# A change to a kernel

A Trainium2 kernel in raw Bass. Each change is traced through the code before it is run; then its result is given, and at the end why.

## The inputs

From the reference program:

~~~python
D_MODEL = 1024
BATCH = 1
SEQ = 512
DEPTH = 1
DEC_BATCH = 8
DEC_SEQ = 1
PAST_LEN = 2048
PAGE_SIZE = 128
HEAD_DIM = 64
HEADS_A = 8
DILATED_CONFIGS = ((128, 1), (512, 4), (2048, 16))
WINDOW_A = 2048
HEADS_B = 8
KV_HEADS_B = 2
GROUP_B = HEADS_B // KV_HEADS_B
WINDOW_B = 128
BLOCK = 128
ROPE_THETA = 10000.0
NORM_EPS = 1e-6
NEG_INF = -1e30
SCALE = HEAD_DIM ** -0.5
WIDTH_A = HEADS_A * HEAD_DIM
WIDTH_B = HEADS_B * HEAD_DIM
KV_WIDTH_B = KV_HEADS_B * HEAD_DIM
IN_WIDTHS = (WIDTH_A, WIDTH_A, WIDTH_A, WIDTH_B, KV_WIDTH_B, KV_WIDTH_B, D_MODEL, D_MODEL)
D_IN = sum(IN_WIDTHS)
SPLIT_POINTS = tuple(int(v) for v in np.cumsum(IN_WIDTHS)[:-1])
N_KEYS = 128
N_EXPERTS = N_KEYS * N_KEYS
PEER_HEADS = 8
PEER_TOPK = 16
PEER_HALF = 128
PEER_QUERY_DIM = 2 * PEER_HALF
PEER_CHUNK = 128
kernel_name = 'hybrid_dilated_swa_peer_step'
_drawn_inputs = setup_inputs
def setup_inputs(seed: int = 0) -> dict:
    key = jax.random.key(seed)
    ks = jax.random.split(key, 20)
    def nrm(k, shape, scale):
        return jax.random.normal(k, shape, jnp.float32) * scale
    win_a = min(WINDOW_A, PAST_LEN)
    win_b = min(WINDOW_B, PAST_LEN)
    return {
        'x_prompt': nrm(ks[0], (BATCH, SEQ, D_MODEL), 1.0),
        'x_sample': nrm(ks[1], (DEC_BATCH, DEC_SEQ, D_MODEL), 1.0),
        'cache_a_k': nrm(ks[2], (DEPTH, DEC_BATCH, win_a, HEADS_A, HEAD_DIM), 1.0),
        'cache_a_v': nrm(ks[3], (DEPTH, DEC_BATCH, win_a, HEADS_A, HEAD_DIM), 1.0),
        'cache_b_k': nrm(ks[4], (DEPTH, DEC_BATCH, win_b, KV_HEADS_B, HEAD_DIM), 1.0),
        'cache_b_v': nrm(ks[5], (DEPTH, DEC_BATCH, win_b, KV_HEADS_B, HEAD_DIM), 1.0),
        'norm_mix': 1.0 + nrm(ks[6], (DEPTH, D_MODEL), 0.1),
        'w_in': nrm(ks[7], (DEPTH, D_MODEL, D_IN), D_MODEL ** -0.5),
        'w_branch_a': nrm(ks[8], (DEPTH, WIDTH_A, D_MODEL), WIDTH_A ** -0.5),
        'w_branch_b': nrm(ks[9], (DEPTH, WIDTH_B, D_MODEL), WIDTH_B ** -0.5),
        'w_out': nrm(ks[10], (DEPTH, D_MODEL, D_MODEL), D_MODEL ** -0.5),
        'sink_b': nrm(ks[11], (DEPTH, HEADS_B), 0.5),
        'norm_ffn': 1.0 + nrm(ks[12], (DEPTH, D_MODEL), 0.1),
        'w_peer_q': nrm(ks[13], (DEPTH, D_MODEL, PEER_HEADS * PEER_QUERY_DIM), D_MODEL ** -0.5),
        'peer_sub_keys': nrm(ks[14], (DEPTH, 2, N_KEYS, PEER_HALF), PEER_HALF ** -0.5),
        'peer_u': nrm(ks[15], (DEPTH, N_EXPERTS, D_MODEL), D_MODEL ** -0.5),
        'peer_v': nrm(ks[16], (DEPTH, N_EXPERTS, D_MODEL), 0.5),
        'norm_final': 1.0 + nrm(ks[17], (D_MODEL,), 0.1),
    }
def setup_inputs(seed=0):
    import zlib
    import numpy as np
    out = dict(_drawn_inputs(seed))
    spreads = {}
    factors = {'sink_b': 7.301}
    for name, (base, spread) in spreads.items():
        noise = np.random.default_rng([zlib.crc32(name.encode()), seed]).standard_normal(out[name].shape)
        drawn = base * np.exp(spread * noise) if base else spread * noise
        out[name] = __import__('jax').numpy.asarray(drawn.astype(out[name].dtype))
    for name, factor in factors.items():
        out[name] = (out[name] * factor).astype(out[name].dtype)
    return out
~~~

## The kernel

This version passes the check below. Parts that the changes do not touch are left out, as marked.

~~~python
import numpy as np
import concourse.bass as bass
from concourse import mybir
from contextlib import ExitStack
P = 128
D = 1024
KO = D // P
SEQ, DEC, PAST = 512, 8, 2048
TILES = SEQ // P
SAMPLE = TILES
ALL = TILES + 1
HD, HA, HB, KVB = 64, 8, 8, 2
NH = HA + HB
WA, WB, WK = HA * HD, HB * HD, KVB * HD
QA, KA, VA, QB, KB, VB = 0, WA, 2 * WA, 3 * WA, 3 * WA + WB, 3 * WA + WB + WK
ZW = 3 * WA + WB + 2 * WK
# ... lines 17 to 20 left out
CHUNK = 512
NK, PH, TOPK = 128, 8, 16
SLOTS = PH * TOPK
# ... lines 24 to 30 left out
QUAD = 4
GATES = 4 * ALL
SLOT0, LAG = 29, 5
G = 2
R = P // G
NHEADS = TILES * PH
UQ = (TILES * SLOTS + DEC) // QUAD
TILE_Q = SLOTS // QUAD
SQ = 124
S0 = SQ * QUAD
RANK = {0: 0, 1: 1, 2: 2, SAMPLE: 3, 3: 4}
def prompt_slot(s):
    return s if s < S0 else s - DEC if s >= S0 + DEC else None
def asked(p):
# ... lines 45 to 50 stand in the diff
LAGS = {"query": 0, "query_out": 0, "score": 1, "score_out": 1, "lists": 3, "sums": 4, "pick": 5, "spread": 6, "weigh": 7, "index": 8}
# ... lines 52 to 58 stand in the diff
    plan = [[] for _ in range(SLOT0 + UQ + LAG + 7)]
    def put(x, *piece):
        plan[x].append(piece)
# ... lines 62 to 96 left out
    for t, (a, b, c, d, e) in {0: (17, 18, 19, 19, 20), 1: (38, 39, 41, 42, 43), 2: (55, 56, 58, 74, 75),
                               SAMPLE: (70, 71, 73, 76, 77), 3: (72, 73, 75, 78, 79)}.items():
        put(a, "branches", t, 0)
        put(b, "branches", t, 1)
        put(c, "merged", t)
# ... lines 102 to 119 stand in the diff
        put(SLOT0 + q + 4, "gelu", n)
        put(SLOT0 + q + 4, "wq", n)
        put(SLOT0 + q + LAG, "turn_w", n)
# ... lines 123 to 127 left out
    for i in range(3):
        put(SLOT0 + SQ + 2 + LAG + 1 + i, "finish", SAMPLE, i)
    return plan
PLAN = layout()
# ... lines 132 to 150 stand in the diff
CHAIN = ("square", "norm", "hidden", "query", "query_out", "score", "score_out", "lists", "sums", "pick")
def beside(x, pieces):
    names = [p[0] for p in pieces]
# ... lines 154 to 156 left out
def other_order(x, pieces, beside):
    if beside == "chain":
        return sorted(pieces, key=lambda p: 0 if p[0] in CHAIN else 1)
    return sorted(pieces, key=lambda p: 3 if beside and p[0] in ATT else 1 if x and p[0] == "gate" else FIRST.get(p[0], 2))
PE_PLAN = [tensor_order(pieces, beside(x, pieces)) for x, pieces in enumerate(PLAN)]
PLAN = [other_order(x, pieces, beside(x, pieces)) for x, pieces in enumerate(PLAN)]
# ... lines 163 to 193 stand in the diff
    f32, u32 = mybir.dt.float32, mybir.dt.uint32
    ALU, ACT, AX = mybir.AluOpType, mybir.ActivationFunctionType, mybir.AxisListType
    q_scratch = nc.dram_tensor("q_scratch", (DEC, WA + WB), f32).ap()
    g_scratch = nc.dram_tensor("g_scratch", (DEC, 2 * D), f32).ap()
    with ExitStack() as ctx:
        def sb(name, shape, dt=f32):
            return ctx.enter_context(nc.sbuf_tensor(name, shape, dt))
        KTW, KBTW = (WA // P) * SEQ, KVB * SEQ
        arena = sb("arena", [P, ALL * ZW + KTW + KBTW])
        GT = sb("GT", [P, ALL, 2 * D])
        WR = sb("WR", [P, 16 * D])
        XS = sb("XS", [P, KO * ALL * P])
        PP = sb("PP", [P, 2 * D])
        GF = sb("GF", [P, 2 * D])
        ident = sb("ident", [P, P])
        skT = sb("skT", [P, 2, NK])
# ... lines 210 to 220 left out
        idG = sb("idG", [P, R])
# ... lines 222 to 235 left out
        Z = arena[:, 0:ALL * ZW].rearrange("p (t n) -> p t n", t=ALL)
# ... lines 237 to 243 left out
        oT_2d = [Z[:, t, 0:D] for t in range(TILES)]
# ... lines 245 to 263 left out
        w_mix = w_ring
        mT = oT + [KD[:, 0:KO * DEC].rearrange("p (k n) -> p k n", k=KO)]
        gate_a = [GT[:, t, 0:D] for t in range(TILES)] + [Z[:, 1, 0:D]]
# ... lines 267 to 276 stand in the diff
        Ssc = XS[:, D + 512:2 * D].rearrange("p (b c n) -> p b c n", b=2, c=2)
        eF = GF[:, 768:768 + SLOTS]
        topv = GF[:, 896:960].rearrange("p (b c k) -> p b c k", b=2, c=2)
# ... lines 280 to 290 stand in the diff
        hss, hstd, hrstd = stats[:, 72:73], stats[:, 73:74], stats[:, 74:75]
        yss, ysum, ystd, yrstd = stats[:, 76:78], stats[:, 78:79], stats[:, 79:80], stats[:, 80:81]
        gsum, grec = stats[:, 82:84], stats[:, 84:86]
        nm_s, den_s, rden_s, es_s = stats[:, 86:88], stats[:, 88:90], stats[:, 92:94], stats[0:64, 94:95]
        epsc = stats[:, 90:91]
        pair = ctx.enter_context(nc.psum_tensor("bank0", [P, 2 * CHUNK], f32))
        bank = [pair[:, 0:CHUNK], pair[:, CHUNK:2 * CHUNK]]
        bank += [ctx.enter_context(nc.psum_tensor(f"bank{i}", [P, CHUNK], f32)) for i in range(2, 8)]
        held = pair[:, :]
        acc = [bank[6:8], bank[2:4]]
        S = {}
        def sem(name):
            S[name] = ctx.enter_context(nc.semaphore(name))
# ... lines 304 to 310 stand in the diff
                  "ystat", "ysum", "ystd", "gexp_in", "gexp", "chosen", "listed", "gated", "y_ready",
                  "id_in", "es_in", "es_out", "es_in_s", "es_out_s", "sg", "swm", "tT", "kd", "eps", "g_out", "ga_in", "gb_in",
                  "eV", "vi", "wS", "sel", "copies_b", "held"):
            sem(n)
        y_out = [sem(f"y_out{t}") for t in range(ALL)]
# ... lines 316 to 322 stand in the diff
        w_in_v = w_in.rearrange("(k p) n -> p k n", p=P)
        w_a_v = w_a.rearrange("(k p) n -> p k n", p=P)
        w_b_v = w_b.rearrange("(k p) n -> p k n", p=P)
        w_o_v = w_o.rearrange("(k p) n -> p k n", p=P)
        w_pq_v = w_pq.rearrange("(k p) n -> p k n", p=P)
# ... lines 328 to 330 left out
        def misc_bank(*item):
            return 4 + MISC[item] % 2
        def filled(eng, *item):
            eng.wait_ge(full[misc_bank(*item)], MISC0 + MISC[item] // 2 + 1)
            return bank[misc_bank(*item)]
        def emptied(eng, *item):
            eng.wait_ge(free[misc_bank(*item)], MISC0 + MISC[item] // 2 + 1)
# ... lines 338 to 344 left out
        def _(sp):
# ... lines 346 to 398 left out
            for t in range(TILES):
                sp.wait_ge(S["rot"], t + 1)
                rows = slice(t * P, (t + 1) * P)
                sp.dma_start(akp[rows, :], Z[:, t, KA:KA + WA]).then_inc(stored[t], 16)
                sp.dma_start(avp[rows, :], Z[:, t, VA:VA + WA]).then_inc(stored[t], 16)
                if t == TILES - 1:
                    sp.dma_start(bkp, Z[:, t, KB:KB + WK]).then_inc(stored[t], 16)
                    sp.dma_start(bvp, Z[:, t, VB:VB + WK]).then_inc(stored[t], 16)
            def branch_weights(batch, c):
# ... lines 408 to 411 left out
                cols = slice(c * CHUNK, (c + 1) * CHUNK)
                sp.dma_start(w_mix[c][:, 0:4, :], w_a_v[:, :, cols]).then_inc(S[f"ab_in{c}"], 16)
                sp.dma_start(w_mix[c][:, 4:8, :], w_b_v[:, :, cols]).then_inc(S[f"ab_in{c}"], 16)
# ... lines 415 to 431 stand in the diff
                present(kv[b % 2], S[f"kv_in{b % 2}"], aks, bks, b)
                sp.dma_start(qbc[b % 2], q_scratch[b, :].partition_broadcast(P)).then_inc(S[f"q_in{b % 2}"], 16)
# ... lines 434 to 438 left out
            def answer(t):
                sp.wait_ge(S["y_ready"], RANK[t] + 1)
                sp.dma_start(y_p[t * P:(t + 1) * P, :], resid[t]).then_inc(y_out[t], 16)
# ... lines 442 to 457 left out
            sp.dma_start(g_scratch, GT[0:DEC, SAMPLE, :]).then_inc(S["g_out"], 16)
            sp.wait_ge(S["sW"], 2)
            sp.dma_start(gffn, g_ffn.partition_broadcast(P)).then_inc(S["gffn_in"], 16)
# ... lines 461 to 515 stand in the diff
            sp.dma_start(y_s, resid[SAMPLE][0:DEC, :]).then_inc(y_out[SAMPLE], 16)
            answer(3)
            for t in range(ALL):
# ... lines 519 to 524 left out
        def _(pool):
            nc.gpsimd.memset(GT[:, SAMPLE, 0:D], 0.0).then_inc(S["x_zero"], 1)
# ... lines 527 to 530 left out
            pool.wait_ge(S["w_in0"], 16)
            for b in range(DEC):
                for src, dst in ((cak, aks), (cav, avs)):
# ... lines 534 to 536 left out
                    nc.gpsimd.dma_start(dst[b, n:PAST - 1, :], src[b, n + 1:PAST, :]).then_inc(S["copies"], 16)
# ... lines 538 to 552 left out
            def fetch_u(s):
                p = prompt_slot(s)
                if s == S0:
                    pool.wait_ge(S["tT"], 1)
# ... lines 557 to 560 left out
                if U_OLD[s] is not None:
                    pool.wait_ge(S["u_used"], U_OLD[s] + 1)
                elif U_AT[s] == 4:
                    pool.wait_ge(S["u_used"], SLOTS)
                elif U_AT[s] == 5:
                    pool.wait_ge(y_out[0], 16)
                elif U_AT[s] == 6:
                    pool.wait_ge(S["held"], 1)
# ... lines 569 to 574 stand in the diff
                if s == 0:
                    filled(pool, "sample_back", 0)
                p = prompt_slot(s)
                if p is not None and p % TOPK == 0:
                    pool.wait_ge(S["vi"], p // TOPK + 1)
                if V_OLD[s] is not None and s % G == 0:
# ... lines 581 to 590 stand in the diff
            for pieces in PLAN:
                for piece in pieces:
                    if piece[0] == "quad":
# ... lines 594 to 601 left out
        def _(act):
# ... lines 603 to 607 left out
            act.wait_ge(S["stat"], ALL)
# ... lines 609 to 623 left out
            def evac(dst, *item, blocks=4, cols=P):
                b = filled(act, *item)
                nc.scalar.activation(dst, b[:, 0:blocks * P].rearrange("p (k n) -> p k n", n=P)[:, :, 0:cols], ACT.Copy)\
                    .then_inc(free[misc_bank(*item)], 1)
# ... lines 628 to 649 left out
            for pieces in PLAN:
                for stage, *at in pieces:
# ... lines 652 to 713 left out
                    elif stage == "sample_turn":
# ... lines 715 to 719 left out
                        last.then_inc(free[misc_bank("sample_turn", 0)], 1)
                    elif stage == "sample_back":
                        act.wait_ge(S["sO"], DEC)
                        nc.scalar.activation(sOb[0:64, :], bank[6][0:64, :], ACT.Copy).then_inc(S["sB"], 1)
                        nc.scalar.activation(sOb[64:P, 3 * P:4 * P], bank[6][64:P, 0:WK], ACT.Copy).then_inc(S["sB"], 1)
# ... lines 725 to 728 left out
                    elif stage == "square":
                        t = at[0]
                        emptied(act, "out", t, 0, 0)
# ... lines 732 to 752 stand in the diff
                        if n >= 2:
                            act.wait_ge(S["listed"], n - 1)
                        evac(Ssc[:, h % 2, :, :], "score", t, h, 0, blocks=2)
# ... lines 756 to 760 left out
                    elif stage == "finish" and at[1] == 0:
                        t = at[0]
                        n, b = (P if t < TILES else DEC), acc[t % 2]
                        act.wait_ge(S["v_used"], (S0 + DEC) // G if t == SAMPLE else (asked(SLOTS * t + SLOTS - 1) + 1) // G)
# ... lines 765 to 773 left out
        def _(pe):
            pe.wait_ge(S["id_in"], 32)
            def transpose_x(m):
                pe.wait_ge(x_in[m], 16)
                for half in range(2):
                    if m:
                        pe.wait_ge(free[half], m)
                    for k in range(4):
                        col = (4 * half + k) * P
# ... lines 783 to 816 left out
            def take(*item):
                i = MISC[item]
                pe.wait_ge(free[4 + i % 2], MISC0 + i // 2)
                return bank[4 + i % 2], full[4 + i % 2]
            def transposes(src, blocks, *item):
                b, landed = take(*item)
                for k in range(blocks):
                    last = nc.tensor.transpose(b[:, k * P:(k + 1) * P], src[:, k * P:(k + 1) * P], ident[:, :])
                last.then_inc(landed, 1)
# ... lines 826 to 843 left out
            def values(t, hd):
# ... lines 845 to 849 left out
                turned, n = turn_at(t, hd)
# ... lines 851 to 871 left out
            def quad(q):
# ... lines 873 to 892 left out
                if t == SAMPLE:
                    pe.wait_ge(S["swm"], 1)
                    for j in range(QUAD):
                        s = QUAD * v + j
                        pe.wait_ge(v_landed[V_AT[s]], 16 * V_FILL[s])
# ... lines 898 to 900 left out
                        if j % G == G - 1:
                            last.then_inc(S["v_used"], 1)
                    return
                pe.wait_ge(S["diag"], p // QUAD + 1)
                for first in range(0, QUAD, G):
                    for j in range(G):
                        s = QUAD * v + first + j
                        pe.wait_ge(v_landed[V_AT[s]], 16 * V_FILL[s])
# ... lines 909 to 915 stand in the diff
            for pieces in PE_PLAN:
                for stage, *at in pieces:
                    if stage == "quad":
                        quad(at[0])
                    elif stage == "gate":
                        c, m = 4 + at[0] // ALL, Z_ORDER[at[0] % ALL]
                        pe.wait_ge(S[f"w_in{c % 2}"], 16 * (c // 2 + 1 + c % 2))
                        b, landed = take("gate", at[0], 0)
# ... lines 924 to 929 left out
                        last.then_inc(landed, 1)
                    elif stage == "gate_sum":
                        c = at[0]
                        emptied(pe, "gate", c * ALL, 0)
                        b, landed = take("gate_sum", c, 0)
                        nc.tensor.matmul(b[0:DEC, :], sel[:, :], GT[:, SAMPLE, c * CHUNK:(c + 1) * CHUNK], start=True, stop=True)\
                            .then_inc(landed, 1)
# ... lines 937 to 965 left out
                    elif stage == "sample_soft":
                        pe.wait_ge(S["qk"], DEC)
                        b, landed = take("sample_soft", 0)
# ... lines 969 to 971 left out
                        b, landed = take("sample_soft", 1)
# ... lines 973 to 977 left out
                    elif stage == "sample_turn":
                        pe.wait_ge(S["sW"], 2)
                        b, landed = take("sample_turn", 0)
# ... lines 981 to 985 left out
                    elif stage == "sample_back":
                        pe.wait_ge(S["sB"], 2)
                        b, landed = take("sample_back", 0)
# ... lines 989 to 992 left out
                    elif stage == "branches":
# ... lines 994 to 1002 left out
                        for br in range(2):
                            b, landed = take("branches", t, c, br)
# ... lines 1005 to 1007 left out
                            last.then_inc(landed, 1)
                    elif stage == "merged":
                        t = at[0]
                        n = P if t < TILES else DEC
                        pe.wait_ge(S["merged"], 2 * MIX_ORDER[t] + 2)
                        for half in range(2):
                            b, landed = take("merged", t, half)
                            for k in range(4):
                                col = (4 * half + k) * P
                                last = nc.tensor.transpose(b[:, k * P:k * P + n], gate_a[t][0:n, col:col + P], ident[0:n, 0:n])
                            last.then_inc(landed, 1)
                    elif stage == "out":
# ... lines 1020 to 1024 left out
                        b, landed = take("out", t, c, 0)
                        for k in range(KO):
                            last = nc.tensor.matmul(b[0:n, :], mT[t][:, k, 0:n], w_mix[c][:, k, :],
                                                    start=(k == 0), stop=(k == KO - 1))
# ... lines 1029 to 1059 stand in the diff
                            b, landed = take("rows", at[0], c)
                            nc.tensor.matmul(b[:, :], ident[0:DEC, at[0]:at[0] + 1].to_broadcast([DEC, P]),
                                             hidden[SAMPLE][0:DEC, c * CHUNK:(c + 1) * CHUNK], start=True, stop=True).then_inc(landed, 1)
                    elif stage == "sample_turn_lists":
                        pe.wait_ge(S["gated"], ALL * PH)
                        for i, src in enumerate((eF, gate_all[:, SAMPLE % 2, :])):
                            b, landed = take("sample_turn_lists", i)
                            nc.tensor.transpose(b[:, 0:P], src, ident[:, :]).then_inc(landed, 1)
        @block.vector
        def _(dve):
# ... lines 1070 to 1077 left out
            for m in range(ALL):
                for half in range(2):
                    dve.wait_ge(full[half], m + 1)
# ... lines 1081 to 1123 left out
            def normalise(t, br):
# ... lines 1125 to 1142 left out
                i, _ = values_at(t, br)
# ... lines 1144 to 1192 left out
            def sample_own():
                b = filled(dve, "sample_back", 0)
                for r in range(2):
                    rows = slice(HD * r, HD * r + HD)
# ... lines 1197 to 1275 left out
            def hold(t):
                for i in range(2):
                    emptied_scores = nth(TILES - 1, NH - 2 + i) + 1
                    dve.wait_ge(free[i], emptied_scores)
                dve.wait_ge(S["u_used"], HELD_FROM[t] * QUAD)
                V_.tensor_copy(held, hidden[t]).then_inc(S["held"], 1)
                dve.wait_ge(S["held"], t)
            def quad(q):
                if q in HELD_FROM.values():
                    hold(q // TILE_Q)
                for j in range(QUAD):
# ... lines 1287 to 1290 left out
                    dve.wait_ge(u_landed[U_AT[s]], 16 * U_FILL[s])
                    p = prompt_slot(s)
                    if p is not None:
                        row = held if q >= HELD_FROM[1] else hidden[q // TILE_Q]
                        V_.scalar_tensor_tensor(u, u, 1.0, row, ALU.mult, ALU.mult,
                                                accum_out=dots[:, p // TOPK % 4, p % TOPK:p % TOPK + 1]).then_inc(S["u_used"], 1)
                    else:
# ... lines 1298 to 1304 stand in the diff
                    dve.wait_ge(S["tT"], 2)
                    dve.wait_ge(S["eps"], 2)
                    V_.tensor_tensor(WM[:, :, :].rearrange("p a b -> p (a b)")[:, 0:64:9], sdots[:, 1, :], gateT[:, :], ALU.mult)\
                        .then_inc(S["swm"], 1)
            def index(t, h):
                n = PH * t + h
                dve.wait_ge(S["eV"], n + 1)
                if t >= 2:
                    dve.wait_ge(S["v_used"], (SLOTS * (t - 2) + TOPK * (h + 1)) // G)
                V_.tensor_copy(eVu[t % 2][:, h * TOPK:(h + 1) * TOPK], eV[:, n % 2, :]).then_inc(S["vi"], 1)
            def weights(n):
# ... lines 1316 to 1318 left out
                V_.tensor_tensor(gelus[:, n % 4, :], gelus[:, n % 4, :], gate_all[:, n // PH % 2, h * TOPK:(h + 1) * TOPK], ALU.mult)\
                    .then_inc(S["w"], 1)
# ... lines 1321 to 1329 stand in the diff
            for pieces in PLAN:
                for stage, *at in pieces:
# ... lines 1332 to 1342 left out
                    elif stage == "turned":
# ... lines 1344 to 1346 left out
                        for c in range(2):
                            V_.tensor_copy(KD.rearrange("p (g c d) -> p g c d", g=KVB, c=2)[:, :, c, :],
                                           Z[:, t, KB:KB + WK].rearrange("p (g d) -> p g d", g=KVB)).then_inc(S["kd"], 1)
# ... lines 1350 to 1380 left out
                        V_.tensor_tensor(ga, ga, gb, ALU.add).then_inc(S["merged"], 1)
                    elif stage == "out":
# ... lines 1383 to 1387 left out
                        V_.tensor_tensor(r, r, b[0:n, :], ALU.add).then_inc(free[misc_bank("out", t, c, 0)], 1)
                    elif stage == "norm":
                        t = at[0]
                        dve.wait_ge(S["hstd"], t + 1)
                        if t == 0:
                            dve.wait_ge(S["gffn_in"], 16)
                        mark(V_.reciprocal(hrstd, hstd))
                        settle()
                        V_.scalar_tensor_tensor(hidden[t], resid[t], hrstd, gffn, ALU.mult, ALU.mult).then_inc(S["hn"], 1)
# ... lines 1397 to 1403 left out
                        weigh(*at)
                    elif stage == "sample_turn_lists":
                        for i, dst in enumerate((idxT, gateT)):
                            b = filled(dve, "sample_turn_lists", i)
                            V_.tensor_copy(dst[:, :], b[:, 0:DEC]).then_inc(S["tT"], 1)
                    elif stage == "finish" and at[1] == 1:
                        t = at[0]
                        n = P if t < TILES else DEC
                        dve.wait_ge(S["ystat"], 2 * RANK[t] + 2)
                        V_.tensor_tensor(ysum[0:n, :], yss[0:n, 0:1], yss[0:n, 1:2], ALU.add).then_inc(S["ysum"], 1)
                    elif stage == "finish" and at[1] == 2:
# ... lines 1415 to 1417 left out
                        if t == 0:
                            dve.wait_ge(S["gfin_in"], 16)
# ... lines 1420 to 1458 left out
def kernel(**inputs):
# ... lines 1460 to 1465 left out
    for name, a in named:
        arrays[f"in_{name}_dram"] = a
        args.append(nc.dram_tensor(f"in_{name}_dram", a.shape, _mybir.dt.from_np(a.dtype), kind="ExternalInput").ap())
    for i, shape in enumerate(_OUTS):
        args.append(nc.dram_tensor(f"out_{i}_dram", shape, _mybir.dt.float32, kind="ExternalOutput").ap())
# ... lines 1471 to 1479 left out
~~~

## The check

Each version is built for the chip and then run in the instruction-level simulator with its race detector on. The run must end, and the outputs must be finite and agree with the reference within bounds. A version can fail by a data race, a semaphore race, a deadlock, NaN or inf, wrong values, a read of memory that it has not written, or a refusal by the build. The simulator fills memory that was never written with NaN and refuses most reads of bytes that still belong to an earlier tile.

## Change 1, to the kernel above

~~~diff
--- before.py
+++ after.py
@@ -45,6 +45,24 @@
     return p if p < S0 else p + DEC
 def asked_q(p):
     return asked(p * QUAD) // QUAD
+JOINT = 2
+COLS = 2 * P + DEC
+LATER = {3: slice(0, P), SAMPLE: slice(P, P + DEC)}
+def block_of(t, h):
+    return (h + (0, PH - 1, PH - 3)[t]) % PH
+def query_buffer(t, h):
+    return 1 if (t, h) == (1, PH - 2) or t == JOINT and h % 2 == 0 else 0
+QUERIES = [(t, h) for t in range(JOINT + 1) for h in range(PH)]
+def query_loads():
+    loads, held, count, user = {}, [None, None], [0, 0], [None, None]
+    for t, h in QUERIES:
+        b = query_buffer(t, h)
+        new = held[b] != block_of(t, h)
+        count[b] += new
+        loads[t, h] = (b, count[b], user[b] if new else None, new)
+        held[b], user[b] = block_of(t, h), (t, h)
+    return loads
+QUERY_LOADS = query_loads()
 HELD_FROM = {t: max(t * TILE_Q, 38) for t in range(1, TILES)}
 LAGS_FIRST = {"query": 0, "query_out": 0, "score": 1, "score_out": 1, "lists": 2, "sums": 3, "pick": 4, "spread": 5, "weigh": 5,
               "index": 6}
@@ -52,7 +70,7 @@
 def head_at(t, h):
     if t == 0:
         return (24, 27, 31, 34, 38, 41, 44, 46)[h]
-    return SLOT0 + {1: 20, 2: 51, 3: 75, SAMPLE: 99}[t] + {1: 4, SAMPLE: 2}.get(t, 3) * h
+    return SLOT0 + {1: 20, 2: 55, 3: 76, SAMPLE: 99}[t] + {1: 4, SAMPLE: 2}.get(t, 3) * h
 def slot_of(i):
     return i if i < 18 else 17 + (i - 17) // 2 if i < 23 else i - 3
 def layout():
@@ -102,18 +120,19 @@
         put(d, "out", t, 0)
         put(e, "out", t, 1)
     for t in range(ALL):
-        x = head_at(t, 0)
-        put(x - 4 if t > 1 else x - 3, "square", t)
-        put(x - 2, "norm", t)
-        put(x - 1, "hidden", t)
+        x = head_at(min(t, JOINT), 0)
+        a, b, c = {0: (3, 2, 1), 1: (3, 2, 1), 2: (8, 7, 6), 3: (4, 3, 2), SAMPLE: (3, 2, 1)}[t]
+        put(x - a, "square", t)
+        put(x - b, "norm", t)
+        put(x - c, "hidden", t)
         for h in range(PH):
             x = head_at(t, h)
             for stage, lag in (LAGS if t else LAGS_FIRST).items():
-                if t == SAMPLE and stage in ("spread", "index"):
+                if t == SAMPLE and stage in ("spread", "index") or t > JOINT and stage in ("query", "query_out"):
                     continue
                 put(x + lag - ((t, h) == (0, 0) and lag >= 2), stage, t, h)
     for b in range(DEC):
-        put(head_at(SAMPLE, PH - 1) + 1 + b, "rows", b)
+        put(head_at(SAMPLE, PH - 1) + 1 + b if b < DEC // 2 else SLOT0 + SQ, "rows", b)
     put(head_at(SAMPLE, PH - 1) + 8, "sample_turn_lists")
     for n in range(NHEADS):
         q = asked_q(4 * n)
@@ -132,19 +151,21 @@
 BIG = ("gate", "branches", "out", "query")
 USES = {"gate": 1, "gate_sum": 1, "turned": 4, "post": 2, "sample_soft": 2, "sample_turn": 1, "sample_back": 1, "branches": 2, "merged": 2, "out": 1,
         "hidden": 2, "query": 1, "score": 1, "rows": 2, "sample_turn_lists": 2}
+def uses_of(piece):
+    return 2 if piece[0] == "query" and piece[1] == JOINT else USES.get(piece[0], 0)
 def tensor_order(pieces, beside):
     head, rest, uses = [], [], 0
     for p in pieces:
-        if p[0] in BIG and uses + USES[p[0]] <= 2 and not any(r[0] in ("turned", "post", "merged", "hidden") for r in pieces):
+        if p[0] in BIG and uses + uses_of(p) <= 2 and not any(r[0] in ("turned", "post", "merged", "hidden") for r in pieces):
             head.append(p)
-            uses += USES[p[0]]
+            uses += uses_of(p)
         else:
             rest.append(p)
     if beside == "chain":
         return sorted(pieces, key=lambda p: 0 if p[0] in CHAIN else 1)
     if beside:
         two = sum(p[0] == "att" for p in rest) == 2
-        rest.sort(key=lambda p: 2 if p[0] == "quad" else 1 if two and p[0] == "att" else 0)
+        rest.sort(key=lambda p: 3 if p[0] == "rows" and p[1] >= DEC // 2 else 2 if p[0] == "quad" else 1 if two and p[0] == "att" else 0)
     return head + rest
 FIRST = {"quad": 0, "gelu": 1, "turn_w": 1, "wq": 2.5, "diag": 1, "index": 1, "square": 1}
 ATT = ("first", "att", "end")
@@ -163,31 +184,28 @@
 MISC = {}
 for _pieces in PE_PLAN:
     for _piece in _pieces:
-        for _j in range(USES.get(_piece[0], 0)):
+        for _j in range(uses_of(_piece)):
             MISC[_piece + (_j,)] = len(MISC)
 MISC0 = 5
 BATCHES = ((0,), (1,), (2, SAMPLE, 3))
 BATCH = {t: i for i, ts in enumerate(BATCHES) for t in ts}
 MIX_ORDER = {t: i for i, t in enumerate((0, 1, 2, SAMPLE, 3))}
-def ring(slots, buffers):
-    where, filled, before, last = [], [], [], {}
+def ring(slots, sizes):
+    order, where, filled, before, last = [], [], [], [], {}
     for s in range(slots):
-        b = buffers(s)
+        if s in sizes:
+            order = list(range(len(order), sizes[s])) + order
+        b = order.pop(0)
+        order.append(b)
         where.append(b)
         before.append(last.get(b))
         filled.append(where.count(b))
         last[b] = s
     return where, filled, before
-UR, VR = 8, 12
-WIDER_U, WIDER_V, WIDEST_V = 44 * QUAD, 56 * QUAD, 80 * QUAD
-def u_buffer(s):
-    return s % 4 if s < WIDER_U else s % 8
-def v_buffer(s):
-    if s < WIDER_V:
-        return s % 8
-    return (s - WIDER_V) % 10 if s < WIDEST_V else (s - WIDEST_V + 10) % 12
-U_AT, U_FILL, U_OLD = ring(TILES * SLOTS + DEC, u_buffer)
-V_AT, V_FILL, V_OLD = ring(TILES * SLOTS + DEC, v_buffer)
+UR, VR = 12, 16
+U_AT, U_FILL, U_OLD = ring(TILES * SLOTS + DEC, {0: 4, 44 * QUAD: 8, 80 * QUAD: UR})
+V_AT, V_FILL, V_OLD = ring(TILES * SLOTS + DEC, {0: 8, 56 * QUAD: 12, 78 * QUAD: VR})
+D_AT, _, D_OLD = ring(TILES * TILE_Q, {0: 4, 60: 6})
 def hybrid_step_kernel(nc, x_p, x_s, cak, cav, cbk, cbv, g_mix, w_in, w_a, w_b, w_o, sink, g_ffn, w_pq, subk,
                        pu, pv, g_fin, masks_d, rope_d, sbias_d, ident_d, iota_d,
                        y_p, y_s, akp, avp, bkp, bvp, aks, avs, bks, bvs):
@@ -267,10 +285,10 @@
         gate_b = [GT[:, t, D:2 * D] for t in range(TILES)] + [Z[:, 2, D:2 * D]]
         hidden, resid = gate_a, gate_b
         w_q0 = GT[:, SAMPLE, :].rearrange("p (k n) -> p k n", k=KO)
-        wide = [WR[:, j * 2 * D:(j + 1) * 2 * D] for j in range(4)] + [arena[:, ALL * ZW:ALL * ZW + 2 * D], PP[:, :]]
-        w_q = [w_q0] + [a.rearrange("p (k n) -> p k n", k=KO) for a in wide]
-        w_q7 = [a.rearrange("p (k n) -> p k n", k=4) for a in (arena[:, ALL * ZW + 2 * D:ALL * ZW + 3 * D],
-                                                               arena[:, SAMPLE * ZW:SAMPLE * ZW + D])]
+        w_q = [w_q0, PP[:, :].rearrange("p (k n) -> p k n", k=KO)]
+        hn_joint = arena[:, ALL * ZW:ALL * ZW + KO * COLS].rearrange("p (k n) -> p k n", k=KO)
+        LQ = COLS - P
+        q_later = WR[:, 0:PH * 2 * LQ].rearrange("p (h c n) -> p h c n", h=PH, c=2)
         gfin, gffn = Z[:, 3, D:2 * D], GF[:, D:2 * D]
         hnT = XS[:, 0:D].rearrange("p (k n) -> p k n", k=KO)
         qpT = XS[:, D:D + 512].rearrange("p (b c n) -> p b c n", b=2, c=2)
@@ -280,11 +298,16 @@
         topi = GF[:, 960:1024].bitcast(u32).rearrange("p (b c k) -> p b c k", b=2, c=2)
         U = [XS[:, (2 + j) * D:(3 + j) * D] for j in range(3)] + [Z[:, 0, 0:D]]
         U += [hidden[0], resid[0], hidden[1], O]
+        U += [PP[:, 0:D], PP[:, D:2 * D]] + [arena[:, ALL * ZW + j * D:ALL * ZW + (j + 1) * D] for j in range(2)]
         V = [WR[:, (8 + j) * D:(9 + j) * D] for j in range(8)]
-        V += [oT_2d[2], oT_2d[3], hidden[2], resid[1]]
-        diag = [Z[:, j // 2, QB + j % 2 * 4 * R:QB + (j % 2 + 1) * 4 * R].rearrange("p (s c) -> p s c", s=4) for j in range(4)]
+        V += [oT_2d[2], oT_2d[3], WR[:, PH * 2 * LQ:PH * 2 * LQ + D], arena[:, SAMPLE * ZW:SAMPLE * ZW + D]]
+        V += [hidden[2], resid[1], GT[:, SAMPLE, 0:D], GT[:, SAMPLE, D:2 * D]]
+        blocks = [Z[:, j // 2, QB + j % 2 * 4 * R:QB + (j % 2 + 1) * 4 * R] for j in range(4)]
+        blocks += [Z[:, t, 2 * D:2 * D + 4 * R] for t in (2, 3)]
+        diag = [a.rearrange("p (s c) -> p s c", s=4) for a in blocks]
         eVu = [Z[:, t, 2 * D:2 * D + SLOTS].bitcast(u32) for t in range(2)]
-        hbc = [WR[:, j * D:(j + 1) * D] for j in range(DEC)]
+        HBC = DEC // 2
+        hbc = [WR[:, (HBC + j) * D:(HBC + j + 1) * D] for j in range(HBC)]
         yjunk = [Z[:, c, VA:VA + CHUNK] for c in range(2)]
         ss, std, rstd = stats[:, 0:5], stats[:, 5:10], stats[:, 10:15]
         nm, den, rden, es = stats[:, 16:32], stats[:, 32:48], stats[:, 48:64], stats[:, 64:72]
@@ -304,7 +327,7 @@
             return S[name]
         full = [sem(f"full{i}") for i in range(8)]
         free = [sem(f"free{i}") for i in range(8)]
-        for n in ("const_in", "w_in0", "w_in1", "ab_in0", "ab_in1", "out_in0", "out_in1", "wq0_in", "gffn_in", "gfin_in",
+        for n in ("const_in", "w_in0", "w_in1", "ab_in0", "ab_in1", "out_in0", "out_in1", "gffn_in", "gfin_in",
                   "x_zero", "copies", "stat", "std", "rstd", "rot", "rot_s", "probs", "pv", "onorm", "merged",
                   "dve", "kvzero", "q_out", "kv_in0", "kv_in1", "q_in0", "q_in1", "v_in0", "v_in1", "v_in2",
                   "qk", "sP", "sE", "sW", "sO", "sB", "sT", "sZ", "hn", "hstat", "hstd", "u_used", "v_used", "gelu", "w", "diag",
@@ -316,7 +339,7 @@
         stored = [sem(f"stored{t}") for t in range(TILES)]
         x_in = [sem(f"x_in{t}") for t in range(ALL)]
         u_landed = [sem(f"u_landed{j}") for j in range(UR)]
-        wq_in = [sem(f"wq_in{h}") for h in range(PH)]
+        wq_in = [sem(f"wq_in{b}") for b in range(2)]
         x_again_in = [sem(f"x_again{t}") for t in range(ALL)]
         v_landed = [sem(f"v_landed{j}") for j in range(VR)]
         block = ctx.enter_context(nc.Block())
@@ -415,17 +438,18 @@
             def out_weights(batch, c):
                 filled(sp, "branches", BATCHES[batch][-1], c, 1)
                 sp.dma_start(w_mix[c], w_o_v[:, :, c * CHUNK:(c + 1) * CHUNK]).then_inc(S[f"out_in{c}"], 16)
-            def query_weights(n):
-                if n:
-                    filled(sp, "query", (n - 1) // PH, (n - 1) % PH, 0)
-                h = n % PH
-                sp.dma_start(w_q0, w_pq_v[:, :, 2 * h * P:(2 * h + 2) * P]).then_inc(S["wq0_in"], 16)
+            def query_weights(t, h):
+                b, _, user, new = QUERY_LOADS[t, h]
+                if not new:
+                    return
+                if user is not None:
+                    filled(sp, "query", *user, 1 if user[0] == JOINT else 0)
+                n = block_of(t, h)
+                sp.dma_start(w_q[b], w_pq_v[:, :, 2 * n * P:(2 * n + 2) * P]).then_inc(wq_in[b], 16)
             def x_again(t):
                 sp.wait_ge(S["merged"], 2 * MIX_ORDER[t] + 2)
                 n = P if t < TILES else DEC
                 sp.dma_start(gate_b[t][0:n, :], x_p[t * P:(t + 1) * P, :] if t < TILES else x_s).then_inc(x_again_in[t], 16)
-            def kept_weights(h):
-                sp.dma_start(w_q[h], w_pq_v[:, :, 2 * h * P:(2 * h + 2) * P]).then_inc(wq_in[h], 16)
             def keys(b):
                 sp.wait_ge(S["qk"], b - 1)
                 past(kv[b % 2], S[f"kv_in{b % 2}"], cak, cbk, b)
@@ -461,55 +485,45 @@
             out_weights(0, 0)
             out_weights(0, 1)
             sp.wait_ge(S["g_out"], 16)
-            query_weights(0)
+            query_weights(0, 0)
             x_again(0)
             branch_weights(1, 0)
             branch_weights(1, 1)
             values(3)
             values(4)
-            query_weights(1)
+            query_weights(0, 1)
             values(5)
             values(6)
-            query_weights(2)
+            query_weights(0, 2)
             values(7)
-            for n in range(3, 6):
-                query_weights(n)
+            for h in range(3, 6):
+                query_weights(0, h)
             out_weights(1, 0)
             out_weights(1, 1)
             x_again(1)
-            query_weights(6)
-            query_weights(7)
+            query_weights(0, 6)
+            query_weights(0, 7)
             branch_weights(2, 0)
             branch_weights(2, 1)
             sp.dma_start(gate_a[SAMPLE][0:DEC, :], g_scratch[:, 0:D]).then_inc(S["ga_in"], 16)
-            query_weights(PH)
-            query_weights(PH + 1)
-            query_weights(PH + 2)
+            for h in range(4):
+                query_weights(1, h)
             x_again(2)
-            query_weights(PH + 3)
-            query_weights(PH + 4)
-            sp.wait_ge(S["onorm"], 2 * TILES - 1)
-            kept_weights(5)
-            filled(sp, "query", 1, 4, 0)
-            kept_weights(0)
+            query_weights(1, 4)
+            query_weights(1, 5)
             sp.wait_ge(S["onorm"], 2 * TILES)
-            kept_weights(6)
-            for half in range(2):
-                sp.dma_start(w_q7[half], w_pq_v[:, 4 * half:4 * half + 4, 14 * P:16 * P]).then_inc(wq_in[7], 16)
+            query_weights(1, 6)
             sp.dma_start(gate_b[SAMPLE][0:DEC, :], g_scratch[:, D:2 * D]).then_inc(S["gb_in"], 16)
             sp.wait_ge(stored[3], 64)
             sp.dma_start(gfin, g_fin.partition_broadcast(P)).then_inc(S["gfin_in"], 16)
+            query_weights(1, 7)
             answer(0)
             x_again(SAMPLE)
             out_weights(2, 0)
             out_weights(2, 1)
             x_again(3)
-            filled(sp, "out", 3, 0, 0)
-            kept_weights(1)
-            kept_weights(2)
-            filled(sp, "out", 3, 1, 0)
-            kept_weights(3)
-            kept_weights(4)
+            for h in range(PH):
+                query_weights(JOINT, h)
             answer(1)
             answer(2)
             sp.wait_ge(S["y_ready"], RANK[SAMPLE] + 1)
@@ -569,6 +583,8 @@
                 elif U_AT[s] == 7:
                     emptied(pool, "post", TILES - 1, 0)
                     emptied(pool, "post", TILES - 1, 1)
+                elif U_AT[s] >= 8:
+                    filled(pool, "query", JOINT, PH - 1, 1)
                 pool.nop(nofuse=True)
                 gather(U[U_AT[s]], pu, expert(s), u_landed[U_AT[s]])
             def fetch_v(s):
@@ -581,10 +597,12 @@
                     pool.wait_ge(S["v_used"], V_OLD[s] // G + 1)
                 elif V_OLD[s] is None and V_AT[s] in (8, 9):
                     filled(pool, "out", (2, 3)[V_AT[s] - 8], 1, 0)
-                elif V_AT[s] == 10 and V_OLD[s] is None:
+                elif V_AT[s] == 12 and V_OLD[s] is None:
                     pool.wait_ge(S["held"], 2)
-                elif V_AT[s] == 11 and V_OLD[s] is None:
+                elif V_AT[s] == 13 and V_OLD[s] is None:
                     pool.wait_ge(y_out[1], 16)
+                elif V_AT[s] >= 14 and V_OLD[s] is None:
+                    filled(pool, "query", JOINT, PH - 1, 1)
                 if s % G == 0:
                     pool.nop(nofuse=True)
                 gather(V[V_AT[s]], pv, expert_v(s), v_landed[V_AT[s]])
@@ -732,21 +750,35 @@
                         emptied(act, "out", t, 1, 0)
                         if t == 1:
                             filled(act, "query", 0, PH - 1, 0)
+                        if t > JOINT:
+                            act.wait_ge(S["hn"], t)
                         nc.scalar.activation(hidden[t] if t >= 2 else XS[:, 0:D], resid[t], ACT.Square, accum_out=hss).then_inc(S["hstat"], 1)
                         act.wait_ge(S["hstat"], t + 1)
                         nc.scalar.activation(hstd, hss, ACT.Sqrt, bias=epsc, scale=1.0 / D).then_inc(S["hstd"], 1)
                     elif stage == "hidden":
-                        evac(hnT[:, 0:4, :], "hidden", at[0], 0)
-                        evac(hnT[:, 4:8, :], "hidden", at[0], 1)
+                        t = at[0]
+                        n = P if t < TILES else DEC
+                        col = {2: 0, 3: P, SAMPLE: 2 * P}.get(t)
+                        dst = hnT if t < JOINT else hn_joint[:, :, col:col + n]
+                        evac(dst[:, 0:4, :], "hidden", t, 0, cols=n)
+                        evac(dst[:, 4:8, :], "hidden", t, 1, cols=n)
                     elif stage == "rows":
-                        filled(act, "query", SAMPLE, PH - 1, 0)
+                        if at[0] >= HBC:
+                            act.wait_ge(S["u_used"], S0 + at[0] - HBC + 1)
                         for c in range(2):
                             b = filled(act, "rows", at[0], c)
-                            nc.scalar.activation(hbc[at[0]][:, c * CHUNK:(c + 1) * CHUNK], b[:, :], ACT.Copy)\
+                            nc.scalar.activation(hbc[at[0] % HBC][:, c * CHUNK:(c + 1) * CHUNK], b[:, :], ACT.Copy)\
                                 .then_inc(free[misc_bank("rows", at[0], c)], 1)
                     elif stage == "query_out":
                         t, h = at
-                        evac(qpT[:, h % 2, :, :], "query", t, h, 0, blocks=2)
+                        if t < JOINT:
+                            evac(qpT[:, h % 2, :, :], "query", t, h, 0, blocks=2)
+                        else:
+                            for c in range(2):
+                                b = filled(act, "query", t, h, c)
+                                nc.scalar.activation(qpT[:, h % 2, c, :], b[:, 0:P], ACT.Copy)
+                                nc.scalar.activation(q_later[:, h, c, :], b[:, P:COLS], ACT.Copy)\
+                                    .then_inc(free[misc_bank("query", t, h, c)], 1)
                     elif stage == "score_out":
                         t, h = at
                         n = PH * t + h
@@ -909,7 +941,7 @@
                     for c in range(2):
                         for j in range(G):
                             s = QUAD * v + first + j
-                            last = nc.tensor.matmul(b[c][R * j:R * j + R, :], diag[p // QUAD % 4][:, s % 4, :],
+                            last = nc.tensor.matmul(b[c][R * j:R * j + R, :], diag[D_AT[p // QUAD]][:, s % 4, :],
                                                     V[V_AT[s]][:, c * CHUNK:(c + 1) * CHUNK],
                                                     start=False, stop=prompt_slot(s) % SLOTS >= SLOTS - G, skip_group_check=True)
                     last.then_inc(S["v_used"], 1)
@@ -1029,31 +1061,41 @@
                         last.then_inc(landed, 1)
                     elif stage == "hidden":
                         t = at[0]
+                        n = P if t < TILES else DEC
                         pe.wait_ge(S["hn"], t + 1)
-                        transposes(hidden[t][:, 0:CHUNK], 4, "hidden", t, 0)
-                        transposes(hidden[t][:, CHUNK:D], 4, "hidden", t, 1)
+                        for half in range(2):
+                            b, landed = take("hidden", t, half)
+                            for k in range(4):
+                                col = (4 * half + k) * P
+                                last = nc.tensor.transpose(b[:, k * P:k * P + n], hidden[t][0:n, col:col + P], ident[0:n, 0:n])
+                            last.then_inc(landed, 1)
                     elif stage == "query":
                         t, h = at
-                        ring = PH * t + h < PH + 5
-                        if ring:
-                            pe.wait_ge(S["wq0_in"], 16 * (PH * t + h + 1))
-                        elif t <= 2:
-                            pe.wait_ge(wq_in[h], 16 if h < PH - 1 else 32)
-                        emptied(pe, "hidden", t, 0)
-                        emptied(pe, "hidden", t, 1)
+                        i, loads, _, _ = QUERY_LOADS[t, h]
+                        pe.wait_ge(wq_in[i], 16 * loads)
+                        for m in (t,) if t < JOINT else (2, 3, SAMPLE):
+                            emptied(pe, "hidden", m, 0)
+                            emptied(pe, "hidden", m, 1)
                         b, landed = take("query", t, h, 0)
                         for c in range(2):
+                            if t == JOINT and c == 1:
+                                b, landed = take("query", t, h, 1)
                             for k in range(KO):
-                                weights = w_q0[:, k, :] if ring else w_q[h][:, k, :] if h < PH - 1 else w_q7[k // 4][:, k % 4, :]
-                                last = nc.tensor.matmul(b[:, c * P:(c + 1) * P], weights[:, c * P:(c + 1) * P], hnT[:, k, :],
+                                out, rows = (b[:, c * P:(c + 1) * P], hnT[:, k, :]) if t < JOINT else (b[:, 0:COLS], hn_joint[:, k, :])
+                                last = nc.tensor.matmul(out, w_q[i][:, k, c * P:(c + 1) * P], rows,
                                                         start=(k == 0), stop=(k == KO - 1))
-                        last.then_inc(landed, 1)
+                            if t == JOINT or c == 1:
+                                last.then_inc(landed, 1)
                     elif stage == "score":
                         t, h = at
-                        emptied(pe, "query", t, h, 0)
+                        n = P if t < TILES else DEC
+                        emptied(pe, "query", min(t, JOINT), h, 0)
+                        if t >= JOINT:
+                            emptied(pe, "query", JOINT, h, 1)
                         b, landed = take("score", t, h, 0)
                         for c in range(2):
-                            last = nc.tensor.matmul(b[:, c * P:(c + 1) * P], qpT[:, h % 2, c, :], skT[:, c, :], start=True, stop=True)
+                            q = qpT[:, h % 2, c, :] if t <= JOINT else q_later[:, h, c, LATER[t]]
+                            last = nc.tensor.matmul(b[0:n, c * P:(c + 1) * P], q, skT[:, c, :], start=True, stop=True)
                         last.then_inc(landed, 1)
                     elif stage == "rows":
                         for c in range(2):
@@ -1298,7 +1340,7 @@
                         b = s - S0
                         emptied(dve, "rows", b, 0)
                         emptied(dve, "rows", b, 1)
-                        V_.scalar_tensor_tensor(u, u, 1.0, hbc[b], ALU.mult, ALU.mult,
+                        V_.scalar_tensor_tensor(u, u, 1.0, hbc[b % HBC], ALU.mult, ALU.mult,
                                                 accum_out=sdots[:, 0, b:b + 1]).then_inc(S["u_used"], 1)
                 if q == SQ + 3:
                     dve.wait_ge(S["sg"], 1)
@@ -1321,9 +1363,9 @@
             def diagonals(n, j):
                 v = 4 * n + j
                 dve.wait_ge(S["wS"], n + 1)
-                if v >= 4:
-                    dve.wait_ge(S["v_used"], (asked(QUAD * (v - 3) - 1) + 1) // G)
-                V_.tensor_tensor(diag[v % 4], idG[:, :].unsqueeze(1).to_broadcast([P, 4, R]),
+                if D_OLD[v] is not None:
+                    dve.wait_ge(S["v_used"], (asked(QUAD * (D_OLD[v] + 1) - 1) + 1) // G)
+                V_.tensor_tensor(diag[D_AT[v]], idG[:, :].unsqueeze(1).to_broadcast([P, 4, R]),
                                  wS[:, n % 2, 4 * j:4 * j + 4].unsqueeze(2).to_broadcast([P, 4, R]), ALU.mult)\
                     .then_inc(S["diag"], 1)
             late_head = [piece for piece in PLAN[SLOT0 - 1] if piece[0] == "att"][-1]
~~~

### Trace

1. Hunks in order.
 - New helpers: `JOINT`, `COLS` = 264, `block_of`, `query_buffer`, `QUERY_LOADS`.
 - `head_at`: tile 2 at 55, tile 3 at 76. `square`/`norm`/`hidden` of 3 and SAMPLE move before head (2,0). `query` is dropped for t > 2. `rows` 4..7 go to x = 153.
 - `uses_of`: a joint query takes two misc banks. PE order puts late rows last.
 - `ring` is rewritten: U 4/8/12, V 8/12/16, diag 4/6.
 - Buffers: `w_q` on GT[SAMPLE] and PP, `hn_joint` on the arena tail, `q_later` in WR, new U, V and diag places, `hbc` halved.
 - Semaphores: `wq0_in` goes, `wq_in` becomes two.
 - SP: weight loads restated.
 - Pool: waits for new slots.
 - ACT: `square`, `hidden`, `rows`, `query_out`. PE: `diag`, `hidden`, `query`, `score`. DVE: `hbc`, `D_OLD`.

2. Does each query find its block? Tile 0 loads blocks 0..7 in buffer 0 (count 8). (1,0) has block 7, already held, and waits 128. (1,1)..(1,5) load 0..4, each after the previous query is filled. (1,6) loads block 5 into buffer 1, count 1. (1,7) loads 6 into buffer 0 with user (1,5). (2,0) wants 5 in buffer 1, held; (2,1) wants 6 in buffer 0, held; (2,2) loads 7 into buffer 1 with user (2,0), waiting `filled(..., 2, 0, 1)`. The last, (2,7), waits for (2,5). Heads are permuted within a token, but sub keys are shared and heads are summed. Tile 3 and SAMPLE take the joint h, so they are consistent. Each reload follows a PE read that itself waited for the load, so counts cannot mix.

3. PP as buffer 1: `sp.wait_ge(S["onorm"], 2 * TILES)` precedes `query_weights(1, 6)`. The attention probabilities are finished by then. Closed.

4. Column layout: `hn_joint` is 8·264 = 2112 of the 3072 tail words. Tile 2 is in 0:128, tile 3 in 128:256, SAMPLE in 256:264. `q_later` keeps 128:264, so `LATER` 0:128 and 128:136 match. The matmul output of 264 fp32 fits one bank of 512. Old KT readers on PE precede the transposes ACT waits for.

5. Are full/free counts balanced? The joint query takes items 0 and 1. PE increments `landed` under `t == JOINT or c == 1`, once per bank; ACT increments free once per c, on the second of two ACTIVATEs. The Trainium skill's PSUM page states that the ScalarE queue is strict FIFO, and the score follows that increment. `score` waits both frees.

6. Joint chain timing. `out` 2 at 74/75, square 76, norm 77, hidden 78. `out` 3 at 78/79, square 80, norm 81, hidden 82. SAMPLE square 81, norm 82, hidden 83. Query (2,0) at 84. `act.wait_ge(S["hn"], t)` for t=3 is 3 and for SAMPLE is 4, met by norms 2 and 3, which protects the shared `hss`/`hstd`. No circle: norm 3 needs only square 3.

7. SP order. `x_again(2)` now sits behind the (1,3) load, waiting for query (1,2) at x = 57; it is wanted at 74. (1,7) waits query (1,5) at x = 69 and precedes `answer(0)`. Slot 177 has U_AT 5 and waits `y_out[0]`, wanted at x = 73, while quads through 43 have their rows. Nothing at x = 69 needs slot 177. `answer(1)` stands after (2,7), which waits query (2,5) at x = 99.

8. V ring. At 224, slots 224..227 get 8, 9, 10, 11. The wait for `out` (3,1) at 225 precedes 226 and 227 in Pool order, and covers WR[2176:3200]. `q_later` ends at 8·2·136 = 2176, so there is no overlap; `hbc` starts at 4096. At 312, 88 mod 12 = 4, so the order is 0..11 with 12..15 in front: pairs stay aligned for the `s % G == 0` wait. 312 waits held ≥ 2, 313 waits `y_out[1]`, 314 and 315 wait the last joint query at x = 105; PE wants quad 78 near x = 113. The exact interleave of fetches is left out; with rows fetched by slot number no circle appears.

9. U ring. 320..323 get 8..11 and wait `filled(pool, "query", JOINT, PH - 1, 1)`. That matmul is the last reader of `hn_joint`; query 7 uses buffer 0, query 6 on PP came earlier on PE. Held by one line.

10. Diag. v = 60, 61 take Z[:, 2/3, 2048:2304], exactly K/V of branch B (ZW = 2304). Could the `bkp` store still read tile 3? SP waits `stored[3]` ≥ 64 before the gfin load, and DVE waits `gfin_in` in finish 0, long before v = 61. v = 62 takes 0 again, D_OLD 56. While depth is 4, D_OLD = v-4 gives the old formula.

11. SAMPLE scores write `b[0:n]` with n = 8, yet `evac` reads 128 partitions. Are the rest unwritten? Tile 3's scores and earlier items filled both misc banks on all partitions, columns 0:256, with finite numbers. The skill's PSUM page says a start matmul clears bits, not data. Garbage rows stay in their lanes and, being finite, become unused columns of the list transposes; `b[:, 0:DEC]` is kept.

12. Rows 4..7 at x = 153. ACT waits u_used ≥ 497..500, produced in DVE quad 124, which needs rows 0..3 only (x = 143..146). DVE quad 125 at 154 waits rows 4..7. PE runs its quad ahead of these rows when `beside` is true (its lines are left out), so V slots are released before PE blocks. Each reuse of `hbc` follows the DVE read.

13. Later heads: tile 2 index at 92+3h against U quad 64+4h at 93+4h and value quads six later; tile 3 starts at 105, its gate half shared with tile 1, whose weights end near 97. SAMPLE weighs from 135, tile 2 ends near 128. Ordered.

14. Weighing: no certain fault appears. The riskiest accesses are the gathers over PP, GT[SAMPLE] and the tail, closed by the wait on the last joint query. The remaining risk is Pool order in unprinted lines. A pass is forecast.

Verdict before the run: it passes the check (chance of passing: 80 in 100).

### Result

The version deadlocked.

~~~text
DeadlockException: Deadlock detected!
simulate(): machine quiescent with 39 timeline(s) still parked — deadlock:
  Core 0: ACT waits for PE, PE waits for ACT.
  Core 0: ACT is stuck at I-6477 (Activation, kernel.py:770): full4 (Sem104) is 97 and must be >= 98. PE
~~~

## Trying a fix

The message has ACT at line 770, the `rows` copy, with `full4` at 97 where 98 is needed, and PE waiting for ACT; the text is cut after "PE". By the `USES` counts the misc items number 192, so count 98 is item 184, `rows` 4. Its `take` needs `free4` at 5 + 92 = 97. Item 182 is the first `sample_turn_lists` bank, and its DVE copy increments `tT`, never `free`, so `free4` stays at 96. Earlier the lists were the last misc items; the change's `SLOT0 + SQ` line puts rows 4 to 7 behind them. The repair must release both banks. Moving the copies' increments to `free`, with both printed `tT` waits replaced by `emptied`, keeps one increment per copy and the late rows in place.

~~~diff
--- before.py
+++ after.py
@@ -568,5 +568,5 @@
                 p = prompt_slot(s)
                 if s == S0:
-                    pool.wait_ge(S["tT"], 1)
+                    emptied(pool, "sample_turn_lists", 0)
                 elif p is not None and p % TOPK == 0:
                     pool.wait_ge(S["chosen"], p // TOPK + 1)
@@ -1345,5 +1345,5 @@
                 if q == SQ + 3:
                     dve.wait_ge(S["sg"], 1)
-                    dve.wait_ge(S["tT"], 2)
+                    emptied(dve, "sample_turn_lists", 1)
                     dve.wait_ge(S["eps"], 2)
                     V_.tensor_tensor(WM[:, :, :].rearrange("p a b -> p (a b)")[:, 0:64:9], sdots[:, 1, :], gateT[:, :], ALU.mult)\
@@ -1448,5 +1448,5 @@
                         for i, dst in enumerate((idxT, gateT)):
                             b = filled(dve, "sample_turn_lists", i)
-                            V_.tensor_copy(dst[:, :], b[:, 0:DEC]).then_inc(S["tT"], 1)
+                            V_.tensor_copy(dst[:, :], b[:, 0:DEC]).then_inc(free[misc_bank("sample_turn_lists", i)], 1)
                     elif stage == "finish" and at[1] == 1:
                         t = at[0]
~~~

Each list copy now brings its bank's `free` to 97, which `take` of row 4 needs. Pool and DVE wait for the same copies as before. Later increments come from rows whose matmuls waited for these counts, so they race with neither wait. A left-out user of `tT` would hang, and the run past row 4 is new ground: Pool order, the halved `hbc`, and values. These risks are moderate; a pass is likelier than not. Chance of passing: 77 in 100.

The patched version passed the check.

The run confirms that the missing `free` increments were the fault and shows no second one; the patched version was not run on a chip. The patch cures the fault and gives up no part of the change. "Pool and DVE wait for the same copies as before" is loose for DVE: `tT` at 2 counted both copies, `emptied` counts only the second, which writes `gateT`. The total of 192 rests partly on left-out `put` lines.

## Why change 1 failed

The deciding rule comes from the code: `take` waits for `MISC0 + i // 2`, which counts every earlier turn on that bank, so each turn that has a successor needs one increment of `free`. A threshold with no incrementer is never met. Before the change `rows` 4 to 7 stood at 147 to 150 and were put ahead of the lists at 150, so no later `take` needed the missing increments. A chip would hang too (not run).

The trace in hindsight. Step 12 went wrong. It tested `rows` 4..7 at 153 against `u_used`, the DVE quads and the reuse of `hbc`, but never against PE's own `take`.

Step 5 asked whether full and free counts balance, then checked the joint query alone. Step 11 reached the list transposes and looked only at their data.

The printed code was enough: `put(head_at(SAMPLE, PH - 1) + 8, "sample_turn_lists")` gives 150, before 153, and the DVE branch for that stage increments no `free`. Step 14's "no certain fault appears" and its forecast of a pass fall with this. It also placed the remaining risk in unprinted Pool lines, whereas the fault was in printed PE and DVE lines. Step 13's "Ordered" concerns the later heads, and the passing run does not contradict it.

To carry over. When a change puts users of a counted bank rotation behind the item that used to be the last on its bank, check that this former last item signals the bank free, because a missing increment is harmless only while nothing follows it on that bank.
